# A change to a kernel

A Trainium2 kernel in raw Bass. Each change is traced through the code before it is run; then its result is given, and at the end why.

## The inputs

From the reference program:

~~~python
D_MODEL = 1024
BATCH = 1
SEQ = 256
DEPTH = 2
DEC_BATCH = 8
DEC_SEQ = 4
PAST_LEN = 1024
PAGE_SIZE = 128
N_A_LAYERS = DEPTH // 2
N_B_LAYERS = DEPTH - N_A_LAYERS
EPS = 1e-6
NEG = -1e30
CHUNK = 128
D_AV = 2 * D_MODEL
A_GROUPS = 8
A_GROUP_DIM = D_AV // A_GROUPS
HEAD_DIM = 64
WINDOWS = (128, 512, 2048)
DILATIONS = (1, 4, 16)
N_GROUPS_B = len(WINDOWS)
HPG = 4
N_HEADS_B = N_GROUPS_B * HPG
ATT_W = N_HEADS_B * HEAD_DIM
PEER_HEADS = 8
N_KEYS = 128
N_EXPERTS = N_KEYS * N_KEYS
D_QUERY = 256
D_HALF = D_QUERY // 2
PEER_TOPK = 16
PEER_BLOCK = 256
kernel_name = "yoco_gmlp_dilated_peer_step"
_drawn_inputs = setup_inputs
def setup_inputs(seed: int = 0) -> dict:
    key = jax.random.key(seed)
    ks = jax.random.split(key, 24)
    f32 = jnp.float32
    def nrm(k, shape, scale):
        return jax.random.normal(k, shape, f32) * scale
    def gain(k, shape):
        return 1.0 + 0.05 * jax.random.normal(k, shape, f32)
    lens = [min(w, PAST_LEN) for w in WINDOWS]
    return {
        'x_prompt': nrm(ks[0], (BATCH, SEQ, D_MODEL), 1.0),
        'x_sample': nrm(ks[1], (DEC_BATCH, DEC_SEQ, D_MODEL), 1.0),
        'cache_kv_w128': nrm(ks[2], (DEC_BATCH, lens[0], 2, HPG, HEAD_DIM), 1.0),
        'cache_kv_w512': nrm(ks[3], (DEC_BATCH, lens[1], 2, HPG, HEAD_DIM), 1.0),
        'cache_kv_w2048': nrm(ks[4], (DEC_BATCH, lens[2], 2, HPG, HEAD_DIM), 1.0),
        'a_norm': gain(ks[5], (N_A_LAYERS, D_MODEL)),
        'a_w_in': nrm(ks[6], (N_A_LAYERS, D_MODEL, 2 * D_AV), D_MODEL ** -0.5),
        'a_v_norm': gain(ks[7], (N_A_LAYERS, D_AV)),
        'a_w_s': nrm(ks[8], (N_A_LAYERS, A_GROUPS, CHUNK, CHUNK), 0.5 * CHUNK ** -0.5),
        'a_b_s': 1.0 + 0.1 * jax.random.normal(ks[9], (N_A_LAYERS, A_GROUPS, CHUNK), f32),
        'a_w_out': nrm(ks[10], (N_A_LAYERS, D_AV, D_MODEL), D_AV ** -0.5),
        'kv_norm': gain(ks[11], (D_MODEL,)),
        'w_kv': nrm(ks[12], (D_MODEL, 2 * ATT_W), D_MODEL ** -0.5),
        'b_norm': gain(ks[13], (N_B_LAYERS, D_MODEL)),
        'b_w_q': nrm(ks[14], (N_B_LAYERS, D_MODEL, ATT_W), D_MODEL ** -0.5),
        'b_w_o': nrm(ks[15], (N_B_LAYERS, ATT_W, D_MODEL), ATT_W ** -0.5),
        'ffn_norm': gain(ks[16], (DEPTH, D_MODEL)),
        'peer_w_q': nrm(ks[17], (DEPTH, D_MODEL, PEER_HEADS * D_QUERY), D_MODEL ** -0.5),
        'peer_sub_keys': nrm(ks[18], (DEPTH, 2, N_KEYS, D_HALF), D_HALF ** -0.5),
        'peer_u': nrm(ks[19], (DEPTH, N_EXPERTS, D_MODEL), D_MODEL ** -0.5),
        'peer_v': nrm(ks[20], (DEPTH, N_EXPERTS, D_MODEL), PEER_HEADS ** -0.5),
        'final_norm': gain(ks[21], (D_MODEL,)),
    }
def setup_inputs(seed=0):
    import zlib
    import numpy as np
    out = dict(_drawn_inputs(seed))
    spreads = {}
    factors = {'b_norm': 3.868}
    for name, (base, spread) in spreads.items():
        noise = np.random.default_rng([zlib.crc32(name.encode()), seed]).standard_normal(out[name].shape)
        drawn = base * np.exp(spread * noise) if base else spread * noise
        out[name] = __import__('jax').numpy.asarray(drawn.astype(out[name].dtype))
    for name, factor in factors.items():
        out[name] = (out[name] * factor).astype(out[name].dtype)
    return out
~~~

## The kernel

This version passes the check below. Parts that the changes do not touch are left out, as marked.

~~~python
from contextlib import ExitStack
import numpy as np
import concourse.bass as bass
from concourse import mybir
F32 = mybir.dt.float32
F16 = mybir.dt.float16
F32R = mybir.dt.float32r
U32 = mybir.dt.uint32
ACT = mybir.ActivationFunctionType
ALU = mybir.AluOpType
AXX = mybir.AxisListType.X
P = 128
D = 1024
DC = D // P
NPROMPT, NB, NS = 256, 8, 4
NSAMP = NB * NS
T = NPROMPT + NSAMP
TILES = [(0, 128), (128, 128), (256, 32)]
EPS = 1e-6
DAV = 2 * D
FC = DAV // P
AG = 8
# ... lines 23 to 26 left out
NK = 128
NQ = 4
EQ = NK // NQ
GT = 8
# ... lines 31 to 33 left out
WINDOWS_OF_GATES = [(0, 15), (3, 15), (0, 15), (0, 15)]
# ... lines 35 to 39 left out
NG, HPG, HD = 3, 4, 64
# ... lines 41 to 54 left out
NSC = SC_NEW + NG * NSAMP
TURNED = [1, 3, 7, 9, 10, 12, 13, 15]
SCOLS = sum(CK) + NG * NSAMP
BLK = 2048
R = 4
HBLK = BLK // 2
# ... lines 61 to 66 stand in the diff
          ("up", 3, None, (2, [], {h: [h] for h in range(8)})), ("down", 2, 3, None),
          ("down", 3, None, (3, [0, 1, 2], {0: [3], 1: [4, 5], 2: [6], 3: [7]}))]
BIG = -3.0e38
TO_ACT = [("v", 12), ("u", FC), ("s0", 9), ("U0", NK), ("kt", 4 * NB), ("s1", 9), ("U1", NK)]
TO_DVE = [("gate", FC), ("wo", DC), ("q0", HP), ("e0", 3), ("V0", NQ * DC),
          ("qb", AC), ("k", AC), ("sc", 2), ("ps", 24), ("ob", DC), ("q1", HP), ("e1", 3),
          ("V1", NQ * DC)]
MEAN_BANK = {1: 7, 2: 3, 3: 3, 4: 3, 5: 7}
def due(done, of, q):
    first, last = WINDOWS_OF_GATES[q]
    return min(GR, max(0, (16 * done - first * of) * GR // ((last - first) * of)))
def gated_after(q):
    out = {h: [] for h in range(EQ + 1)}
    for it in range(2):
# ... lines 81 to 87 left out
    at, out = 0, {}
# ... lines 89 to 92 left out
def build(nc, i, o):
    A0, D0 = starts(TO_ACT), starts(TO_DVE)
    with ExitStack() as ctx:
        def sem(name):
            return ctx.enter_context(nc.semaphore(name))
        cursor = {"at": (nc.sbuf_base + 31) // 32 * 32}
        def at_address(name, at, shape, dt=F32):
            return nc.alloc_sbuf_tensor_at(name, shape, dt, offset=at)
# ... lines 101 to 106 left out
        ring, ring_at = place("ring", [P, R, BLK])
        w_lo = at_address("w_lo", ring_at, [P, 2 * R, HBLK], F32R)
        wide, wide_at = place("wide", [P, 16 * T])
# ... lines 110 to 115 left out
        eh_hi = at_address("eh_hi", early_at, [P, DC, T], F32R)
        eh_lo = at_address("eh_lo", early_at + 4 * DC * T, [P, DC, T], F32R)
        ew_hi = at_address("ew_hi", early_at + 8 * DC * T, [P, HI_SLOTS, HBLK], F32R)
        C_lo = at_address("C_lo", big_at, [P, 2, EQ, T], F32R)
        stat, _ = place("stat", [P, 16])
# ... lines 121 to 129 left out
        hots, hots_at = place("hots", [P, 1664])
        work = at_address("work", hots_at, [P, 5632])
        C_hi, shared_at = place("C_hi", [P, EQ, T], F32R)
        cursor["at"] = hots_at + 4 * 5632
        hT, _ = place("hT", [P, DC, T])
# ... lines 135 to 138 left out
        cursor["at"] = max(cursor["at"], shared_at + 4 * EQ * T)
        assert cursor["at"] <= nc.sbuf_usable_end
        ps = ctx.enter_context(nc.psum_tensor("ps", [P, 8, 512], F32))
        def view(t, at, *shape, parts=P):
            n = int(np.prod(shape))
            v = t[0:parts, at:at + n]
            if len(shape) == 1:
                return v
            names = "abcd"[:len(shape)]
# ... lines 148 to 153 stand in the diff
        bss = view(big, DAV + AG * P, AG, NSAMP)
        wsp = view(big, 3328, AG, P)
        wss = view(big, 4352, AG, NSAMP)
        maskp = view(big, 4608, P)
        masks = view(big, 4736, NSAMP)
        iota = view(big, 15872, P)
# ... lines 160 to 162 left out
        S = view(big, EQ * T, HP, NK)
        cand = view(big, EQ * T + 2048, PH, TOP * TOP)
        eq = view(big, EQ * T + 4096, PH * TOP, TOP)
# ... lines 166 to 179 left out
        C = view(big, 0, 2, EQ, T)
# ... lines 181 to 194 left out
        PsN = view(wide, 4032, NG, NSAMP * HPG + 16)
# ... lines 196 to 203 left out
        gained_in_wide = squares_in_wide
        root_cols = warm[:, 5:8]
        hv = at_address("hv", hots_at, [P, DC, 2 * T], F32R)
        qn = slots[0:NSAMP].rearrange("p a b -> p (a b)")[:, 0:AW]
        landed = [sem(f"landed{r}") for r in range(R)]
        blocks_begun = sem("blocks_begun")
        x_loaded = [sem(f"x_loaded{k}") for k in range(NX)]
        consts_loaded, mix_loaded = sem("consts_loaded"), sem("mix_loaded")
        act_full, act_free = sem("act_full"), sem("act_free")
        dve_full, dve_free = sem("dve_full"), sem("dve_free")
        ones_set = sem("ones_set")
        x_ready = sem("x_ready")
# ... lines 216 to 221 stand in the diff
        hi_made, lo_made = sem("hi_made"), sem("lo_made")
        halves_begun = sem("halves_begun")
        ehi_made, elo_made, ehalves_begun = sem("ehi_made"), sem("elo_made"), sem("ehalves_begun")
        eh_hi_made, eh_lo_made = sem("eh_hi_made"), sem("eh_lo_made")
        h_hi_made, h_lo_made = sem("h_hi_made"), sem("h_lo_made")
        C_hi_made, C_lo_made = sem("C_hi_made"), sem("C_lo_made")
        sub_keys_loaded, sbias_loaded = sem("sub_keys_loaded"), sem("sbias_loaded")
        v_square, v_ready, ws_ready, ug_ready = sem("v_square"), sem("v_ready"), sem("ws_ready"), sem("ug_ready")
# ... lines 230 to 248 left out
        block = ctx.enter_context(nc.Block())
        @block.sync
        def _(sp):
# ... lines 252 to 255 left out
            for name in ("w_in_v", "w_in_u", "w_out", "peer_q0", "U0", "V0", "w_q", "w_k", "w_v",
# ... lines 257 to 260 left out
                if name.startswith("U"):
# ... lines 262 to 268 left out
                    for s, b0 in order:
                        with sp.Fori(0, per // R) as it:
                            for r in range(R):
                                sp.wait_ge(blocks_begun, it * R + (n + r - R + 2))
                                sp.dma_start(ring[:, r, :], s[it * R + (b0 + r)]).then_inc(landed[r], 16)
                        n += per
                    continue
                for b in range(src.shape[0]):
                    if n >= R:
                        sp.wait_ge(blocks_begun, n - R + 2)
                    sp.dma_start(ring[:, n % R, :], src[b]).then_inc(landed[n % R], 16)
                    n += 1
        @block.gpsimd
        def _(pool):
# ... lines 283 to 290 left out
            pool.dma_start(wsp, i["wsp"]).then_inc(mix_loaded, 16)
            pool.dma_start(wss[0:NSAMP], i["wss"]).then_inc(mix_loaded, 16)
            pool.dma_start(maskp, i["maskp"]).then_inc(mix_loaded, 16)
            pool.dma_start(masks[0:NSAMP], i["masks"]).then_inc(mix_loaded, 16)
            pool.wait_ge(v_ready, 1)
            pool.dma_start(o["a_v_prompt"], v[:, 1, :]).then_inc(av_saved, 16)
            pool.dma_start(o["a_v_sample"], v[0:NSAMP, 2, :]).then_inc(av_saved, 16)
# ... lines 298 to 309 left out
            pool.wait_ge(dve_free, D0["V0"] + 3 * DC)
# ... lines 311 to 321 left out
            pool.wait_ge(dve_free, D0["qb"] + AC)
            pool.memset(PsT[:, :, NSAMP * HPG:], 0.0).then_inc(pads_cleared, 1)
            pool.memset(PsN[:, :, NSAMP * HPG:], 0.0).then_inc(pads_cleared, 1)
            for b in range(NB):
                pool.wait_ge(act_free, A0["kt"] + 4 * (b + 1))
                load_cache(b, 1, vc_loaded)
            pool.wait_ge(dve_free, D0["k"] + AC)
# ... lines 329 to 331 left out
            pool.dma_start(o["v_sample"], av[0:NSAMP, 2, :]).then_inc(kv_saved, 16)
            for c in (0, DC // 2):
                pool.wait_ge(h_ready, 4 * DC + c + DC // 2)
                pool.dma_start(o["yT"][:, c:c + DC // 2, :], hT[:, c:c + DC // 2, :]).then_inc(out_done, 16)
# ... lines 336 to 339 left out
        def _(pe):
            state = {"block": 0, "half": 0}
            def arrived(n, i4=None, rounds=0):
                want = 16 * (n // R + 1)
                pe.wait_ge(landed[n % R], want if i4 is None else i4 * (16 * rounds) + want)
                return n % R
            def act_bank(stage, k):
                if k < 4:
                    if A0[stage] > 0:
                        pe.wait_ge(act_free, A0[stage])
                else:
                    pe.wait_ge(act_free, A0[stage] + k - 3)
                return k % 4
            def dve_bank(stage, k):
                if k < 4:
                    if D0[stage] > 0:
                        pe.wait_ge(dve_free, D0[stage])
                else:
                    pe.wait_ge(dve_free, D0[stage] + k - 3)
                return 4 + k % 4
            def mean_square(nth):
                if nth < 5:
                    pe.wait_ge(squares_added, nth)
                    pe.matmul(ps[:, MEAN_BANK[nth], 0:T], ones[:], rs[:, 1, :], start=True, stop=True).then_inc(mean_full, 1)
                    return
                src = hT
                for c in range(DC):
# ... lines 367 to 402 stand in the diff
                        pe.wait_ge(elo_made, e0 + h + 1 if it is None else it * 8 + (e0 + h + 1))
                        pe.wait_ge(dve_free, d0 + h - 3 if it is None else it * 8 + (d0 + h - 3))
                        for c in range(DC):
                            if it is None and h == 0:
                                pe.wait_ge(eh_lo_made, (layer + 1) * DC + c + 1)
                            at = slice(c * P, (c + 1) * P)
                            out = ps[:, 4 + h % 4, 0:T]
                            one = pe.matmul(out, ew_hi[:, h % HI_SLOTS, at], eh_hi[:, c, :], start=(c == 0), stop=False)
                            two = pe.matmul(out, ew_hi[:, h % HI_SLOTS, at], eh_lo[:, c, :], start=False, stop=False)
                            three = pe.matmul(out, w_lo[:, h % (2 * R), at], eh_hi[:, c, :],
                                              start=False, stop=(c == DC - 1))
                            if c == 0:
                                if h % 2 == 0:
                                    one.then_inc(blocks_begun, 1)
                                two.then_inc(ehalves_begun, 1)
                            if c == DC - 1:
                                three.then_inc(dve_full, 1)
                        if it is None and h == 1:
                            mean_square(2 + 2 * layer)
                eight(None)
# ... lines 423 to 431 left out
            for fg in range(4):
                if fg >= 2:
                    pe.wait_ge(act_free, 3 * (fg - 1))
                for hf in range(4):
                    n = 4 * fg + hf
                    pe.wait_ge(elo_made, n + 1)
                    for m, (t0, tn) in enumerate(TILES):
                        out = ps[0:tn, 3 * (fg % 2) + m, :]
                        for cc in range(2):
# ... lines 441 to 443 left out
                            at = slice(cc * 512, (cc + 1) * 512)
                            one = pe.matmul(out, value_weights(c, m, False), ew_hi[:, n % HI_SLOTS, at],
                                            start=(c == 0), stop=False)
                            two = pe.matmul(out, value_weights(c, m, False), w_lo[:, n % (2 * R), at],
                                            start=False, stop=False)
                            last = pe.matmul(out, value_weights(c, m, True), ew_hi[:, n % HI_SLOTS, at],
                                             start=False, stop=(c == DC - 1))
                            if m == 0 and cc == 0:
                                if n % 2 == 0:
                                    one.then_inc(blocks_begun, 1)
                                two.then_inc(ehalves_begun, 1)
                        if hf == 3:
                            last.then_inc(act_full, 1)
                    if n == 1:
                        mean_square(1)
                    if n == 3:
                        pe.wait_ge(root_made, 1)
                        for mm, (tt, tnn) in enumerate(TILES):
# ... lines 462 to 487 stand in the diff
                project_queries(layer)
                pe.wait_ge(dve_free, D0[f"q{layer}"] + HP)
                pe.wait_ge(sub_keys_loaded, 16 * (layer + 1))
                for m, (t0, tn) in enumerate(TILES):
                    for g4 in range(4):
                        if m < 2 or g4 == 0:
                            b = act_bank(f"s{layer}", 4 * m + g4)
                        rows = slice(0, P) if m < 2 else slice(32 * g4, 32 * g4 + tn)
                        for j in range(4):
                            hp = 4 * g4 + j
                            last = pe.matmul(ps[rows, b, j * NK:(j + 1) * NK], qT[:, hp, t0:t0 + tn],
                                             skT[:, layer, hp % 2, :], start=True, stop=True)
                        if m < 2 or g4 == 3:
                            last.then_inc(act_full, 1)
                def slot_transposes():
                    for m in range(3):
                        pe.wait_ge(slot_ready, layer + 1)
                        b = dve_bank(f"e{layer}", m)
# ... lines 506 to 513 left out
                        last.then_inc(dve_full, 1)
# ... lines 515 to 526 left out
                def up_whole(q):
                    n0 = state["block"]
                    k0 = A0[f"U{layer}"] + q * EQ
                    pe.wait_ge(act_free, A0[f"U{layer}"])
                    with pe.Fori(0, 2) as it:
                        for bl in range(8):
                            r = arrived(n0 + bl, it, 2)
                            for j in range(2 * bl, 2 * bl + 2):
                                pe.wait_ge(act_free, it * 16 + (k0 + j - 3))
                                for c in range(DC):
# ... lines 537 to 539 left out
                                    if c == 0 and j % 2 == 0:
                                        last.then_inc(blocks_begun, 1)
                                last.then_inc(act_full, 1)
                    state["block"] += EQ // 2
                def product(out, h, tile, hi, lo, start, stop):
                    at = slice(tile * P, (tile + 1) * P)
                    one = pe.matmul(out, w_hi[:, h % HI_SLOTS, at], hi, start=start, stop=False)
                    two = pe.matmul(out, w_hi[:, h % HI_SLOTS, at], lo, start=False, stop=False)
                    if tile == 0:
                        if h % 2 == 0:
                            one.then_inc(blocks_begun, 1)
                        two.then_inc(halves_begun, 1)
                    return pe.matmul(out, w_lo[:, h % (2 * R), at], hi, start=False, stop=stop)
                def up(q, gates=None):
                    h0 = state["half"]
                    k0 = A0[f"U{layer}"] + q * EQ
                    with pe.Fori(0, 2) as it:
                        for h in range(16):
                            pe.wait_ge(lo_made, it * 16 + (h0 + h + 1))
                            pe.wait_ge(act_free, it * 16 + (k0 + h - 3))
                            for c in range(DC):
                                last = product(ps[:, h % 4, 0:T], h, c, h_hi[:, c, :], h_lo[:, c, :],
                                               c == 0, c == DC - 1)
                                if c == DC - 1:
                                    last.then_inc(act_full, 1)
# ... lines 565 to 615 left out
            def key_products(b):
# ... lines 617 to 621 left out
                for g in (1, 2, 0):
                    n = CK[g] * CS[g]
                    for c in range(2):
                        dst = ps[c * 64:c * 64 + 64, 6, 0:512] if g == 1 else (
# ... lines 626 to 722 left out
            for fg in range(3):
                r = arrived(state["block"])
                for m, (t0, tn) in enumerate(TILES):
                    n = 3 * fg + m
                    if n < 2:
                        pe.wait_ge(act_free, A0["s1"])
                    else:
                        pe.wait_ge(values_free, n - 1)
                    for c in range(DC):
                        last = pe.matmul(ps[0:tn, n % 2, 0:256], hkv[:, c, t0:t0 + tn], ring[:, r, c * 256:(c + 1) * 256],
                                         start=(c == 0), stop=(c == DC - 1))
                        if m == 0 and c == 0:
                            last.then_inc(blocks_begun, 1)
# ... lines 736 to 786 left out
            for c in range(DC):
                b = dve_bank("ob", c)
                for f in range(AC):
                    k = c * AC + f
                    if k % 16 == 0:
                        r = arrived(state["block"])
                    last = pe.matmul(ps[:, b, 0:T], ring[:, r, (k % 16) * P:(k % 16 + 1) * P], hT[:, f, :],
                                     start=(f == 0), stop=(f == AC - 1))
                    if k % 16 == 0:
                        last.then_inc(blocks_begun, 1)
                        state["block"] += 1
# ... lines 798 to 804 stand in the diff
        def _(act):
            def full(stage, k):
                act.wait_ge(act_full, A0[stage] + k + 1)
                return k % 4
            def norm_part(nth, e0=None):
                if nth > 1:
                    act.wait_ge(x_ready, nth - 1)
                for k in range(NX):
                    if nth == 1:
                        act.wait_ge(x_loaded[k], 16)
                    piece = slice(k * DC // NX, (k + 1) * DC // NX)
                    dst = squares_in_wide if nth <= 2 else hT
                    act.activation(dst[:, piece, :], xT[:, piece, :], ACT.Square).then_inc(squares, 1)
                if e0 is not None:
                    early_upper(e0, HI_LEAD)
                act.activation(warm[:, nth - 1:nth], ones[:, 0:1], ACT.Sqrt)
                act.wait_ge(ms_ready, nth if nth == 1 else nth + 1)
                act.activation(rs[:, 1, :], rs[:, 0, :], ACT.Sqrt).then_inc(root_ready, 1)
            def early_upper(e0, k):
                bl = early_block[e0 // 16] + k // 2
                act.wait_ge(landed[bl % R], 16 * (bl // R + 1))
                if e0 + k >= HI_SLOTS:
# ... lines 827 to 838 stand in the diff
            act.wait_ge(ones_set, 1)
            for c in range(DC):
                act.wait_ge(gained, c + 1)
                act.activation(hv[:, c, 0:T], hT[:, c, :], ACT.Copy).then_inc(hv_hi_made, 1)
            for k in range(HI_LEAD):
                early_upper(0, k)
            norm_part(1, 0)
            for k in range(16):
                fg, hf = k // 4, k % 4
                if k:
                    early_upper((k + HI_LEAD) // 16 * 16, (k + HI_LEAD) % 16)
                if 6 <= k < 6 + DC:
                    early_h(k - 6)
                if hf == 3:
                    if fg == 0:
                        act.wait_ge(cols_ready, 1)
                    if fg == 3:
                        early_upper(16, HI_LEAD)
                    for m, (t0, tn) in enumerate(TILES):
                        act.wait_ge(act_full, 3 * fg + m + 1)
                        act.activation(v[0:tn, m, fg * 512:(fg + 1) * 512], ps[0:tn, 3 * (fg % 2) + m, :],
                                       ACT.Gelu_apprx_tanh, scale=root_cols[0:tn, m:m + 1]).then_inc(act_free, 1)
            act.wait_ge(act_free, A0["u"])
            act.wait_ge(moved, 1)
            for m, (t0, tn) in enumerate(TILES):
# ... lines 864 to 877 stand in the diff
                        early_upper(e0, c - 4)
                norm_part(2 + 2 * layer, e0)
                for k in range(HI_LEAD + 1, 16):
                    early_upper(e0, k)
                block0 = first_split_block[layer]
                def upper_part(k, it=None, per=16):
                    n = layer * SPLIT + k
                    bl = block0 + k // 2
                    want = 16 * (bl // R + 1)
                    act.wait_ge(landed[bl % R], want if it is None else it * (2 * per) + want)
                    if n >= HI_SLOTS or it is not None:
                        begun = n - HI_SLOTS + 2
                        act.wait_ge(halves_begun, begun if it is None else it * per + begun)
                    act.activation(w_hi[:, k % HI_SLOTS, :], ring[:, bl % R, (k % 2) * HBLK:(k % 2 + 1) * HBLK],
                                   ACT.Copy).then_inc(hi_made, 1)
                def gates_applied(q):
                    act.wait_ge(gate_free, (layer * NQ + q + 1) * NGG + CREDIT)
                    if q:
                        act.wait_ge(dve_full, D0[f"V{layer}"] + q * DC)
                def upper_C(q, pieces):
                    for e0, e1 in pieces:
                        act.activation(C_hi[:, e0:e1, :], C[:, q % 2, e0:e1, :], ACT.Copy).then_inc(C_hi_made, 1)
                def up(nth, q, split=None):
                    k0 = nth * EQ + HI_LEAD
                    u0 = A0[f"U{layer}"] + q * EQ
                    def step(h, it=None):
                        upper_part(k0 + h, it, 8)
                        act.wait_ge(act_full, u0 + h + 1 if it is None else it * 8 + (u0 + h + 1))
                        e = h if it is None else it * 8 + h
                        act.activation(C[:, q % 2, e, :], ps[:, h % 4, 0:T], ACT.Gelu_apprx_tanh).then_inc(act_free, 1)
# ... lines 908 to 935 left out
                for m in range(2):
                    for g4 in range(4):
                        b = full(f"s{layer}", 4 * m + g4)
                        act.activation(S2[:, m, g4 * 512:(g4 + 1) * 512], ps[:, b, :], ACT.Copy).then_inc(act_free, 1)
                b = full(f"s{layer}", 8)
                act.activation(Ssam.rearrange("p a b -> p (a b)"), ps[:, b, :], ACT.Copy).then_inc(act_free, 1)
                act.wait_ge(h_ready, (1 + 2 * layer) * DC + DC)
                act.activation(h_hi[:], hT[:], ACT.Copy).then_inc(h_hi_made, 1)
                k0 = A0[f"U{layer}"]
                with act.Fori(0, EQ // 8) as it:
                    for j in range(8):
                        act.wait_ge(act_full, it * 8 + (k0 + j + 1))
                        act.activation(C[:, 0, it * 8 + j, :], ps[:, j % 4, 0:T],
                                       ACT.Gelu_apprx_tanh).then_inc(act_free, 1)
# ... lines 950 to 1011 left out
            for n in range(9):
                fg, m = n // 3, n % 3
                tn = TILES[m][1]
# ... lines 1015 to 1019 left out
                if n:
                    u = n - 1
                    for half in range(u % 2 + 1):
                        b = turned_bank()
                        act.activation(PpT(u)[:, NG * half:NG * half + NG, :].rearrange("p a b -> p (a b)"),
                                       ps[:, b, 0:NG * P], ACT.Copy).then_inc(turned_free, 1)
# ... lines 1026 to 1031 left out
            for u in range(8):
# ... lines 1033 to 1035 left out
                dst = hT[row:row + HD, :, m * P:(m + 1) * P]
# ... lines 1037 to 1042 left out
        def _(dve):
# ... lines 1044 to 1047 left out
            def last_step():
                it = count["it"]
                dve.wait_ge(dstep, count["n"] if it is None else it * count["per"] + count["n"])
# ... lines 1051 to 1060 left out
            def full(stage, k):
                dve.wait_ge(dve_full, D0[stage] + k + 1)
# ... lines 1063 to 1067 left out
            def early_lower(e0, k):
                dve.wait_ge(ehi_made, e0 + k + 1)
                dve.tensor_tensor(w_lo[:, k % (2 * R), :], ring[:, k // 2 % R, k % 2 * HBLK:(k % 2 + 1) * HBLK],
                                  ew_hi[:, k % HI_SLOTS, :], ALU.subtract).then_inc(elo_made, 1)
            def norm(nth, e0=None):
# ... lines 1073 to 1078 left out
                if e0 is not None:
                    early_lower(e0, HI_LEAD)
                dve.wait_ge(mean_full, nth)
                dve.tensor_scalar(rs[:, 0, :], ps[:, MEAN_BANK[nth], 0:T], 1.0 / D, EPS, ALU.mult, ALU.add).then_inc(ms_ready, 1)
                dve.wait_ge(root_ready, nth if nth == 1 else nth + 1)
                link(dve.reciprocal(rs[:, 2, :], rs[:, 1, :]))
                if e0 is not None:
                    early_lower(e0, HI_LEAD + 1)
                newton(rs[:, 2, :], rs[:, 0, :], rs[:, 1, :])
            def early_lower_h(before, c, src=hT):
                dve.wait_ge(eh_hi_made, before + c + 1)
                dve.tensor_tensor(eh_lo[:, c, :], src[:, c, :], eh_hi[:, c, :], ALU.subtract).then_inc(eh_lo_made, 1)
            def scaled_chunk(gain, c, out=hT):
                dve.scalar_tensor_tensor(out=out[:, c, :], in0=xT[:, c, :], scalar=gains[:, gain, c:c + 1],
                                         in1=rs[:, 2, :], op0=ALU.mult, op1=ALU.mult).then_inc(h_ready, 1)
            def gained_chunk(gain, c, out):
# ... lines 1095 to 1100 stand in the diff
                        early_lower_h(before, c - 1, out)
                    dve.wait_ge(dve_free, D0[stage] + c + 1)
                    gained_chunk(gain, c, out)
                    if DC - 1 - HI_LEAD <= c < DC - 1:
                        early_lower(e0, c - (DC - 1 - HI_LEAD))
                dve.engine_nop().then_inc(x_ready, 1)
                early_lower_h(before, DC - 1, out)
            dve.memset(stat[:], 1.0).then_inc(moved, 1)
            dve.engine_nop().then_inc(gate_free, CREDIT)
            dve.wait_ge(consts_loaded, 16 * 3)
            def value_low(c):
                dve.wait_ge(hv_hi_made, c + 1)
                dve.tensor_tensor(hv[:, c, T + NSAMP:2 * T], hT[:, c, 0:NPROMPT], hv[:, c, 0:NPROMPT], ALU.subtract)
                dve.tensor_tensor(hv[:, c, T:T + NSAMP], hT[:, c, NPROMPT:T], hv[:, c, NPROMPT:T],
                                  ALU.subtract).then_inc(hv_lo_made, 1)
            for c in range(DC):
                if c % (DC // NX) == 0:
                    dve.wait_ge(x_loaded[c * NX // DC], 16)
                gained_chunk(0, c, hT)
# ... lines 1120 to 1123 left out
            for k in range(HI_LEAD):
                early_lower(0, k)
# ... lines 1126 to 1131 left out
            dve.tensor_copy(root_cols[0:NSAMP, 2:3], ps[0:NSAMP, 6, 2 * P:2 * P + 1]).then_inc(cols_ready, 1)
# ... lines 1133 to 1143 left out
            dve.tensor_tensor(wsp, wsp, maskp.unsqueeze(1).broadcast_to((P, AG, P)), ALU.mult)
            dve.tensor_tensor(wss[0:NSAMP], wss[0:NSAMP],
                              masks[0:NSAMP].unsqueeze(1).broadcast_to((NSAMP, AG, NSAMP)), ALU.mult).then_inc(ws_ready, 1)
            for k in range(HI_LEAD + 1):
                early_lower(16, k)
            dve.wait_ge(v_square, 1)
            dve.tensor_scalar(stat[:, 3:6], stat[:, 0:3], 1.0 / DAV, EPS, ALU.mult, ALU.add).then_inc(ms_ready, 1)
            early_lower(16, HI_LEAD + 1)
            dve.wait_ge(root_ready, 2)
            link(dve.reciprocal(stat[:, 9:12], stat[:, 6:9]))
            newton(stat[:, 9:12], stat[:, 3:6], stat[:, 12:15])
            for m, (t0, tn) in enumerate(TILES):
                last = dve.scalar_tensor_tensor(out=v[0:tn, m, :], in0=v[0:tn, m, :], scalar=stat[0:tn, 9 + m:10 + m],
                                                in1=vgain[0:tn], op0=ALU.mult, op1=ALU.mult)
# ... lines 1158 to 1169 stand in the diff
                link(dve.tensor_tensor(ps[:, b, NPROMPT:T], ps[:, b, NPROMPT:T], bss[:, g, :], ALU.add))
# ... lines 1171 to 1179 stand in the diff
                    dve.tensor_tensor(qT[:, c, :], ps[:, b, 0:T], rs[:, 2, :], ALU.mult).then_inc(dve_free, 1)
                    if 1 <= c < 16 - HI_LEAD - 1:
                        early_lower(e0, HI_LEAD + 1 + c)
                    if 4 <= c < 4 + DC:
                        scaled_chunk(1 if layer == 0 else 4, c - 4)
                def take_wait():
                    dve.memset(stat[:, 15:16], 0.0)
# ... lines 1187 to 1231 left out
                dve.wait_ge(act_free, A0[f"U{layer}"])
                route(2, Ssam, SH)
                dve.wait_ge(h_hi_made, layer + 1)
                dve.tensor_tensor(h_lo[:], hT[:], h_hi[:], ALU.subtract).then_inc(h_lo_made, 1)
# ... lines 1236 to 1248 left out
                def lower_part(n):
                    N = layer * SPLIT + n
                    dve.wait_ge(hi_made, N + 1)
                    dve.tensor_tensor(w_lo[:, n % (2 * R), :], ring[:, n // 2 % R, n % 2 * HBLK:(n % 2 + 1) * HBLK],
                                      w_hi[:, n % HI_SLOTS, :], ALU.subtract).then_inc(lo_made, 1)
# ... lines 1254 to 1285 left out
                def apply_gates(q, j):
                    dve.wait_ge(gate_full, (layer * NQ + q) * NGG + j + 1)
                    dst = C[:, q % 2, :, j * GT:(j + 1) * GT]
# ... lines 1289 to 1293 left out
                def lower_C(q, chunks):
                    for k in chunks:
                        e0, e1 = CCHUNKS[k]
# ... lines 1297 to 1303 left out
                for nth, (kind, q, gates, lows) in enumerate(STAGES):
# ... lines 1305 to 1312 left out
                    for h in range(EQ):
# ... lines 1314 to 1320 left out
                        if kind == "down" and h % 4 == 3:
                            add_output(q, h // 4)
                            if layer == 0 and q == NQ - 1:
                                dve.wait_ge(dve_free, D0["V0"] + q * DC + h // 4 + 1)
# ... lines 1325 to 1328 left out
                dve.wait_ge(dve_free, D0[f"V{layer}"] + NQ * DC)
# ... lines 1330 to 1339 left out
            for n in range(AC):
                dve.wait_ge(dve_full, D0["k"] + n + 1)
                dve.tensor_copy(ak[:, n, :], ps[:, 4 + n % 2, 0:T]).then_inc(dve_free, 1)
            dve.wait_ge(sbias_loaded, 16)
            dve.wait_ge(dve_full, D0["sc"] + 2)
# ... lines 1345 to 1356 left out
            dve.wait_ge(dve_free, D0["ps"])
            link(dve.reduce_max(stat[:, 9:10], Ss, AXX))
            dve.tensor_scalar(stat[:, 9:10], stat[:, 9:10], -1.0, None, ALU.mult).then_inc(sm_in, 1)
            dve.wait_ge(dist_loaded, 16)
            def unit_scores(u):
# ... lines 1362 to 1365 left out
                dve.wait_ge(dve_full, D0["ps"] + 3 * u + 3)
# ... lines 1367 to 1370 left out
                dve.wait_ge(dve_free, D0["ps"] + 3 * u + 3)
# ... lines 1372 to 1376 left out
            link(dve.reciprocal(stat[:, 10:11], stat[:, 10:11]))
            dve.tensor_scalar(Ss, Ss, stat[:, 10:11], None, ALU.mult).then_inc(sm_out, 1)
            for u in range(8):
# ... lines 1380 to 1382 left out
                total = stat[:, 12 + 2 * m:13 + 2 * m]
# ... lines 1384 to 1387 left out
            for n in range(2 * NG):
                half, g = n // NG, n % NG
                for pr in range(2):
                    turned = ps[:, (2, 3, 7)[n // 2], n % 2 * 256 + pr * P:n % 2 * 256 + (pr + 1) * P].rearrange(
                        "p (b r) -> p b r", b=4)
                    for j in range(2):
                        rows, at = slice(j * HD, (j + 1) * HD), NS * (2 * pr + j)
                        last = dve.tensor_copy(
                            hT[rows, 2 * g + pr, NPROMPT + 16 * half:NPROMPT + 16 * half + 16].rearrange(
# ... lines 1397 to 1403 stand in the diff
                scaled_chunk(5, c)
def _lhs_blocks(w):
    m = w.shape[1] // 256
    return w.reshape(8, 128, m, 2, 128).transpose(2, 1, 3, 0, 4).reshape(m, 128, 2048)
def _constants():
# ... lines 1409 to 1413 left out
    for g, (w, d) in enumerate(zip(WINDOWS, DILS)):
# ... lines 1415 to 1434 left out
def _layout(a):
# ... lines 1436 to 1446 left out
    i["wss"] = np.tile(ws[:, :4, :4].transpose(2, 0, 1), (8, 1, 8))
# ... lines 1448 to 1484 left out
~~~

## The check

Each version is built for the chip and then run in the instruction-level simulator with its race detector on. The run must end, and the outputs must be finite and agree with the reference within bounds. A version can fail by a data race, a semaphore race, a deadlock, NaN or inf, wrong values, a read of memory that it has not written, or a refusal by the build. The simulator fills memory that was never written with NaN and refuses most reads of bytes that still belong to an earlier tile.

## Change 1, to the kernel above

~~~diff
--- before.py
+++ after.py
@@ -61,6 +61,7 @@
 HI_SLOTS = 4
 HI_LEAD, LO_LEAD = 3, 2
 SPLIT = 7 * EQ
+GATE_LAG = 7
 CCHUNKS = [(0, 1), (1, 3), (3, 6), (6, 10), (10, 14), (14, 19), (19, 25), (25, 32)]
 STAGES = [("up", 1, 0, None), ("down", 0, 1, (0, [0, 1, 2], {0: [3], 1: [4, 5], 2: [6], 3: [7]})),
           ("up", 2, None, (1, [], {h: [h] for h in range(8)})), ("down", 1, 2, None),
@@ -148,6 +149,8 @@
             return v.rearrange(f"p ({' '.join(names)}) -> p {' '.join(names)}",
                                **{c: s for c, s in zip(names, shape)})
         uT = view(wide, 0, FC, T)
+        ug_hi = at_address("ug_hi", hots_at, [P, FC, T], F32R)
+        ug_lo = at_address("ug_lo", wide_at, [P, FC, T], F32R)
         v = view(mid, 0, 3, DAV)
         vgain = view(big, 0, DAV)
         bsp = view(big, DAV, AG, P)
@@ -216,6 +219,7 @@
         squares = sem("squares")
         ms_ready, root_ready = sem("ms_ready"), sem("root_ready")
         h_ready, gained = sem("h_ready"), sem("gained")
+        ug_hi_made, ug_lo_made = sem("ug_hi_made"), sem("ug_lo_made")
         hv_hi_made, hv_lo_made = sem("hv_hi_made"), sem("hv_lo_made")
         mean_full, squares_added = sem("mean_full"), sem("squares_added")
         root_made, root_turned, cols_ready = sem("root_made"), sem("root_turned"), sem("cols_ready")
@@ -367,36 +371,43 @@
                     pe.wait_ge(squares, (nth - 1) * NX + c * NX // DC + 1)
                     last = pe.matmul(ps[:, MEAN_BANK[nth], 0:T], ones[:], src[:, c, :], start=(c == 0), stop=(c == DC - 1))
                 last.then_inc(mean_full, 1)
-            def project_split(stage, e0, fresh):
-                def eight(it):
-                    for h in range(8):
-                        pe.wait_ge(elo_made, e0 + h + 1 if it is None else it * 8 + (e0 + h + 1))
-                        if it is None and h < 4:
-                            pe.wait_ge(act_free, A0[stage] - 3 if h < 3 else A0[stage] - 2)
-                        else:
-                            free = A0[stage] + h - 3
-                            pe.wait_ge(act_free, free if it is None else it * 8 + free)
-                        for c in range(DC):
-                            if it is None and h == 0:
-                                pe.wait_ge(eh_lo_made, fresh + c + 1)
-                            at = slice(c * P, (c + 1) * P)
-                            out = ps[:, h % 4, 0:T]
-                            one = pe.matmul(out, ew_hi[:, h % HI_SLOTS, at], eh_hi[:, c, :], start=(c == 0), stop=False)
-                            two = pe.matmul(out, ew_hi[:, h % HI_SLOTS, at], eh_lo[:, c, :], start=False, stop=False)
-                            three = pe.matmul(out, w_lo[:, h % (2 * R), at], eh_hi[:, c, :],
-                                              start=False, stop=(c == DC - 1))
-                            if c == 0:
-                                if h % 2 == 0:
-                                    one.then_inc(blocks_begun, 1)
-                                two.then_inc(ehalves_begun, 1)
-                            if c == DC - 1:
-                                three.then_inc(act_full, 1)
-                eight(None)
-                with pe.Fori(1, 2) as it:
-                    eight(it)
+            def mixer_gate(c):
+                b = dve_bank("gate", c)
+                g = c * P // 256
+                for m, (t0, tn) in enumerate(TILES):
+                    w = wsp[:, g, :] if m < 2 else wss[0:NSAMP, g, :]
+                    last = pe.matmul(ps[:, b, t0:t0 + tn], v[0:tn, m, c * P:(c + 1) * P], w, start=True, stop=True)
+                last.then_inc(dve_full, 1)
+            def mixer_u():
+                for h in range(16):
+                    pe.wait_ge(elo_made, 16 + h + 1)
+                    if h < 4:
+                        pe.wait_ge(act_free, A0["u"] - 3 if h < 3 else A0["u"] - 2)
+                    else:
+                        pe.wait_ge(act_free, A0["u"] + h - 3)
+                    for c in range(DC):
+                        if h == 0:
+                            pe.wait_ge(eh_lo_made, c + 1)
+                        at = slice(c * P, (c + 1) * P)
+                        out = ps[:, h % 4, 0:T]
+                        one = pe.matmul(out, ew_hi[:, h % HI_SLOTS, at], eh_hi[:, c, :], start=(c == 0), stop=False)
+                        two = pe.matmul(out, ew_hi[:, h % HI_SLOTS, at], eh_lo[:, c, :], start=False, stop=False)
+                        three = pe.matmul(out, w_lo[:, h % (2 * R), at], eh_hi[:, c, :],
+                                          start=False, stop=(c == DC - 1))
+                        if c == 0:
+                            if h % 2 == 0:
+                                one.then_inc(blocks_begun, 1)
+                            two.then_inc(ehalves_begun, 1)
+                    three.then_inc(act_full, 1)
+                    if h == GATE_LAG:
+                        pe.wait_ge(v_ready, 1)
+                        pe.wait_ge(ws_ready, 1)
+                        pe.wait_ge(act_free, A0["u"])
+                    if h >= GATE_LAG:
+                        mixer_gate(h - GATE_LAG)
                 state["block"] += 8
             def project_queries(layer):
-                e0, d0 = 16 * (layer + 2), D0[f"q{layer}"]
+                e0, d0 = 16 * (layer + 3), D0[f"q{layer}"]
                 pe.wait_ge(act_free, A0[f"s{layer}"])
                 def eight(it):
                     for h in range(8):
@@ -462,26 +473,26 @@
                             last = pe.transpose(ps[0:tnn, 6, mm * P:(mm + 1) * P], rs[:, 2, tt:tt + tnn], ident[:])
                         last.then_inc(root_turned, 1)
             state["block"] += 8
-            project_split("u", 16, 0)
-            pe.wait_ge(v_ready, 1)
-            pe.wait_ge(ws_ready, 1)
-            for c in range(FC):
-                b = dve_bank("gate", c)
-                g = c * P // 256
-                for m, (t0, tn) in enumerate(TILES):
-                    w = wsp[:, g, :] if m < 2 else wss[0:NSAMP, g, :]
-                    last = pe.matmul(ps[:, b, t0:t0 + tn], v[0:tn, m, c * P:(c + 1) * P], w, start=True, stop=True)
-                last.then_inc(dve_full, 1)
+            mixer_u()
+            for c in range(16 - GATE_LAG, FC):
+                mixer_gate(c)
             for c in range(DC):
-                r = arrived(state["block"])
                 b = dve_bank("wo", c)
-                for f in range(FC):
-                    if c == 0:
-                        pe.wait_ge(ug_ready, f + 1)
-                    last = pe.matmul(ps[:, b, 0:T], ring[:, r, f * P:(f + 1) * P], uT[:, f, :],
-                                     start=(f == 0), stop=(f == FC - 1))
-                    if f == 0:
-                        last.then_inc(blocks_begun, 1)
+                for n in range(2 * c, 2 * c + 2):
+                    pe.wait_ge(elo_made, 32 + n + 1)
+                    for k in range(8):
+                        f = n % 2 * 8 + k
+                        if c == 0:
+                            pe.wait_ge(ug_lo_made, f + 1)
+                        at = slice(k * P, (k + 1) * P)
+                        out = ps[:, b, 0:T]
+                        one = pe.matmul(out, ew_hi[:, n % HI_SLOTS, at], ug_hi[:, f, :], start=(f == 0), stop=False)
+                        two = pe.matmul(out, ew_hi[:, n % HI_SLOTS, at], ug_lo[:, f, :], start=False, stop=False)
+                        last = pe.matmul(out, w_lo[:, n % (2 * R), at], ug_hi[:, f, :], start=False, stop=(f == FC - 1))
+                        if k == 0:
+                            if n % 2 == 0:
+                                one.then_inc(blocks_begun, 1)
+                            two.then_inc(ehalves_begun, 1)
                 last.then_inc(dve_full, 1)
                 state["block"] += 1
             def peer(layer):
@@ -798,7 +809,7 @@
                 last.then_inc(dve_full, 1)
             peer(1)
             mean_square(5)
-        early_block = [0, 8, 8 + 8 + DC, 8 + 8 + DC + 8 + 8 * EQ // 2 + 12]
+        early_block = [0, 8, 8 + 8, 8 + 8 + DC, 8 + 8 + DC + 8 + 8 * EQ // 2 + 12]
         first_split_block = [8 + 8 + DC + 8 + EQ // 2]
         first_split_block.append(first_split_block[0] + SPLIT // 2 + 3 + 3 + 3 + 3 + 8 + EQ // 2)
         @block.scalar
@@ -827,12 +838,6 @@
                     act.wait_ge(ehalves_begun, e0 + k - HI_SLOTS + 2)
                 act.activation(ew_hi[:, k % HI_SLOTS, :], ring[:, bl % R, (k % 2) * HBLK:(k % 2 + 1) * HBLK],
                                ACT.Copy).then_inc(ehi_made, 1)
-            def early_outputs(stage, e0, dst, function, first=0, last=16):
-                for c in range(first, last):
-                    if HI_LEAD < c + HI_LEAD < 16:
-                        early_upper(e0, c + HI_LEAD)
-                    act.wait_ge(act_full, A0[stage] + c + 1)
-                    act.activation(dst[:, c, :], ps[:, c % 4, 0:T], function).then_inc(act_free, 1)
             def early_h(c):
                 act.wait_ge(h_ready, c + 1)
                 act.activation(eh_hi[:, c, :], hT[:, c, :], ACT.Copy).then_inc(eh_hi_made, 1)
@@ -864,14 +869,29 @@
                 junk = work[0:tn, m * DAV:(m + 1) * DAV] if m < 2 else view(big, 16384, DAV, parts=tn)
                 last = act.activation(junk, v[0:tn, m, :], ACT.Square, accum_out=stat[0:tn, m:m + 1])
             last.then_inc(v_square, 1)
-            early_outputs("u", 16, uT, ACT.Gelu_apprx_tanh, 0, 2)
-            act.wait_ge(ms_ready, 2)
-            act.activation(stat[:, 6:9], stat[:, 3:6], ACT.Sqrt).then_inc(root_ready, 1)
-            early_outputs("u", 16, uT, ACT.Gelu_apprx_tanh, 2)
+            def gated_high(c):
+                act.wait_ge(ug_ready, c + 1)
+                act.activation(ug_hi[:, c, :], uT[:, c, :], ACT.Copy).then_inc(ug_hi_made, 1)
+            for c in range(FC):
+                if c == 2:
+                    act.wait_ge(ms_ready, 2)
+                    act.activation(stat[:, 6:9], stat[:, 3:6], ACT.Sqrt).then_inc(root_ready, 1)
+                if c:
+                    early_upper((16 + c + HI_LEAD) // 16 * 16, (c + HI_LEAD) % 16)
+                act.wait_ge(act_full, A0["u"] + c + 1)
+                act.activation(uT[:, c, :], ps[:, c % 4, 0:T], ACT.Gelu_apprx_tanh).then_inc(act_free, 1)
+                if c > GATE_LAG:
+                    gated_high(c - GATE_LAG - 1)
+            for c in range(FC - GATE_LAG - 1, FC):
+                gated_high(c)
+            early_upper(32, HI_LEAD)
             def peer(layer):
-                e0 = 16 * (layer + 2)
+                e0 = 16 * (layer + 3)
                 src = hT if layer == 0 else gained_in_wide
                 for c in range(DC):
+                    if layer == 0:
+                        for k in range(4 + 2 * c, min(6 + 2 * c, 16)):
+                            early_upper(32, k)
                     act.wait_ge(gained, (1 + 2 * layer) * DC + c + 1)
                     act.activation(eh_hi[:, c, :], src[:, c, :], ACT.Copy).then_inc(eh_hi_made, 1)
                     if 4 <= c < 4 + HI_LEAD:
@@ -1095,6 +1115,9 @@
                 dve.tensor_scalar(out[:, c, :], xT[:, c, :], gains[:, gain, c:c + 1], None, ALU.mult).then_inc(gained, 1)
             def add_chunks(stage, gain, before, out, e0):
                 for c in range(DC):
+                    if stage == "wo":
+                        for k in range(4 + 2 * c, min(6 + 2 * c, 16)):
+                            early_lower(32, k)
                     b = full(stage, c)
                     dve.tensor_tensor(xT[:, c, :], xT[:, c, :], ps[:, b, 0:T], ALU.add).then_inc(dve_free, 1)
                     if c:
@@ -1158,12 +1181,10 @@
                 if m == 2:
                     last.then_inc(v_ready, 1)
                 early_lower(16, HI_LEAD + 2 + m)
-            for k in range(HI_LEAD + 5, 16):
-                early_lower(16, k)
-            dve.wait_ge(act_free, A0["s0"])
-            for c in range(FC):
+            def gated(c):
                 b = full("gate", c)
                 g = c * P // 256
+                dve.wait_ge(act_free, A0["u"] + c + 1)
                 dve.tensor_tensor(ps[:, b, 0:NPROMPT].rearrange("p (m t) -> p m t", m=2),
                                   ps[:, b, 0:NPROMPT].rearrange("p (m t) -> p m t", m=2),
                                   bsp[:, g:g + 1, :].broadcast_to((P, 2, P)), ALU.add)
@@ -1171,9 +1192,24 @@
                 dve.tensor_tensor(uT[:, c, :], uT[:, c, :], ps[:, b, 0:T], ALU.mult).then_inc(dve_free, 1)
                 dve.wait_ge(dve_free, D0["gate"] + c + 1)
                 dve.engine_nop().then_inc(ug_ready, 1)
-            add_chunks("wo", 1, DC, hT, 32)
+            def gated_low(c):
+                dve.wait_ge(ug_hi_made, c + 1)
+                dve.tensor_tensor(ug_lo[:, c, :], uT[:, c, :], ug_hi[:, c, :], ALU.subtract).then_inc(ug_lo_made, 1)
+            for k in range(HI_LEAD + 5, 16):
+                early_lower(16, k)
+                gated(k - HI_LEAD - 5)
+            for c in range(16 - HI_LEAD - 5, FC):
+                early = c - (16 - HI_LEAD - 5)
+                if early < HI_LEAD:
+                    early_lower(32, early)
+                gated(c)
+                gated_low(early)
+            for c in range(8, FC):
+                gated_low(c)
+            early_lower(32, HI_LEAD)
+            add_chunks("wo", 1, DC, hT, 48)
             def peer(layer):
-                e0 = 16 * (layer + 2)
+                e0 = 16 * (layer + 3)
                 norm(2 + 2 * layer, e0)
                 for c in range(HP):
                     b = full(f"q{layer}", c)
@@ -1397,7 +1433,7 @@
                                 "p (b t) -> p b t", b=4), turned[rows, :, at:at + NS])
             last.then_inc(samples_out, 1)
             dve.wait_ge(kv_saved, 16 * 3)
-            add_chunks("ob", 4, 2 * DC, gained_in_wide, 48)
+            add_chunks("ob", 4, 2 * DC, gained_in_wide, 64)
             peer(1)
             norm(5)
             for c in range(DC):
~~~

### Trace

1. Hunks in order.
- `GATE_LAG = 7`.
- `ug_hi` at `hots_at`, `ug_lo` at `wide_at` (over `uT`); semaphores `ug_hi_made`, `ug_lo_made`.
- PE: `project_split` becomes `mixer_u` with interleaved `mixer_gate` (u banks 0-3, gate banks 4-7); `e0` of the queries is now `16 * (layer + 3)`.
- PE: w_out becomes split halves, waiting on `elo_made` 32+n+1 and `ug_lo_made`.
- `early_block` gains an entry.
- ACT: `early_outputs` goes; `gated_high` and `early_upper(32, k)` arrive, the latter partly inside `peer(0)`.
- DVE: `early_lower(32, k)` in `add_chunks("wo")`; `gated`, `gated_low`; e0 arguments 48 and 64.

2. Does `ug_hi` fit? 16·288·4 = 18432 bytes from `hots_at`. `work` reserves 22528 there and `hT` starts after it. `hv` lies on the same bytes; its PE readers finished before `act_full` 12, which ACT waited for. The Square junk in `work` precedes `v_square`. DVE waits that before v_ready, and `gated_high` waits on `ug_ready`, later still. This closes for the printed users.

3. Is `ug_lo` over `uT` sound? ACT reads `uT[:, c]` and raises `ug_hi_made`. DVE waits c+1 and then subtracts in place, same index to same index. PE waits `ug_lo_made` f+1 while c == 0, and later c need no more. `squares_in_wide` for norm 2 waits `x_ready` 1, which follows every `full("wo", c)`. Closed.

4. Can u and gate deadlock? At h = 7 PE waits `v_ready`. DVE reaches it after lowers 4, 5, 6 of e0 = 16, whose uppers ACT makes at c = 1, 2, 3, and `root_ready` 2 comes at c = 2. PE has already begun h = 0..7 as far as lowers allow.
- `gated(0)` follows lower 8; gate 0 follows h = 7, which needs elo 24 (lower 7).
- Middle: ACT c = 9 makes upper 12 on ehalves 26, so h = 9 begun, elo 26, lower 9, upper 9 at c = 6.
- Last: ACT c = 15 makes upper(32, 2) on ehalves 32, h = 15 begun.
- Upper(32, 3) needs 33, wo half 0, which needs elo 33 and `ug_lo_made` 1, both earlier on DVE.
No cycle.

5. Banks: the last v round (fg = 3) uses 3, 4, 5. Gates 4-7 begin after `act_free >= A0["u"]` = 12, and ACT passed `cols_ready` before those, so DVE is done with bank 6; its read of bank 7 precedes `v_ready`. u banks keep the old waits. Closed.

6. Block bases: 0, 8, 16, 24, 24+8+128+12 = 172, all multiples of R = 4, so `ring[:, k // 2 % R]` agrees with `bl % R`. w_out half n = 2c + (0 or 1) holds f 0-7 or 8-15. `blocks_begun` still rises once per block. Closed.

7. The counters `ehi_made` and `elo_made` assume that halves are made in the order of e0+k. Does wo followed by the queries keep that order? ACT `peer(0)` runs, per c, `early_upper(32, k)` for k in `range(4 + 2 * c, min(6 + 2 * c, 16))`, and after `eh_hi`, `if 4 <= c < 4 + HI_LEAD: ... early_upper(e0, c - 4)` with e0 = 48.
- c = 0: 4, 5. c = 3: 10, 11.
- c = 4: (32,12), (32,13), then (48,0).
- c = 5: (32,14), (32,15), then (48,1).
`ehi_made` is therefore 46 after (32,13), 47 after (48,0), 48 after (32,14) and 49 after (32,15). The order is broken: (48,0) is counted as half 46.

8. DVE does the same. `add_chunks`, `stage == "wo"`, c = 4: lowers (32,12), (32,13), elo 45, 46. After `gained_chunk`, `DC - 1 - HI_LEAD` = 4 <= 4, so `early_lower(48, 0)`. It waits `ehi_made` 49 and raises `elo_made` to 47. Only at c = 5 come (32,14), (32,15), raising 48 and 49.

9. Does this hang first? DVE waits for 49.
- ACT (48,0) waits ehalves 48-4+2 = 46, wo half 13 begun. PE needs elo 46 (there since the start of c = 4) and bank wait `D0["wo"]` + 3, met.
- Block 24 loads on `blocks_begun` 22, block 21 begun, met.
- ACT (32,14) waits ehalves 44 and (32,15) waits 45, both met; block 23 loads on `blocks_begun` 21.
So 49 arrives and DVE moves on. No hang here.

10. Does DVE read `ew_hi` too early for (32,14)? Its wait is 47, which (48,0) meets, but DVE has already waited for 49 in `early_lower(48, 0)`, so ACT's write of slot 2 is complete. The DVE side closes by that earlier wait.

11. Does PE? For wo half n = 14 (output 7) it waits `elo_made >= 32 + 14 + 1` = 47, plus `dve_bank("wo", 7)`, `dve_free` `D0["wo"]` + 4, met when DVE finished c = 3. The 47th increment is lower(48,0), not lower(32,14). PE then reads `w_lo[:, 14 % 8 = 6, at]`, while DVE writes `w_lo[:, 6, :]` in lower(32,14), whose increment is the 48th. Could another wait order them?
- The `ug_lo_made` waits exist only for c == 0.
- `ehalves_begun` points the other way.
- PE has no other wait before n = 14. Half 15 waits 48, the completion of (32,14), and its own lower is the 49th, so it is uncovered too.
The write at slot 6 and the read of it are unordered.

12. How certain is it? Lower(48,0) always precedes lower(32,14) in DVE's program order, and the increment that releases PE is always that one. The Trainium skill's architecture page says that engines run in parallel and order themselves only through semaphores, so nothing on PE's queue holds it for DVE's next instruction. Both sides name the same SBUF bytes under `w_lo`, one writing in place over the ring.

13. Weighing: the u/gate interleave, `ug_lo` over `uT`, the banks and the block bases are ordered by the printed waits. The fault is the crossed order of wo halves 14 and 15 against query half 0. Each counter has one incrementing engine in a fixed order, so this is less a semaphore race than a wait that covers the wrong write. The expected first report is a data race on `w_lo` slot 6 between DVE's subtract and PE's matmul. Raw upper weights used there would also disturb output 7, but the detector should meet the race first.

Verdict before the run: it fails with a data race (chance of passing: 4 in 100).

### Result

The version read memory that it had not written, or went out of bounds.

~~~text
RuntimeError: Attempt to read data for sbuf tensor w_lo_51 (id: 8) accessed memory that's potentially conflicting with
  - ring_50 (line 101, 
~~~

## Trying a fix

Steps 7 and 11 found this fault. `w_lo_51` is most likely wo half 14's slot 6: the 47th `elo_made` comes from lower(48, 0), so PE reads bytes still belonging to `ring_50` (line 101, its allocation). Query lead halves must follow wo half 15 on ACT and DVE.

~~~diff
--- before.py
+++ after.py
@@ -895,6 +895,6 @@
                     act.wait_ge(gained, (1 + 2 * layer) * DC + c + 1)
                     act.activation(eh_hi[:, c, :], src[:, c, :], ACT.Copy).then_inc(eh_hi_made, 1)
-                    if 4 <= c < 4 + HI_LEAD:
-                        early_upper(e0, c - 4)
+                    if DC - HI_LEAD <= c:
+                        early_upper(e0, c - (DC - HI_LEAD))
                 norm_part(2 + 2 * layer, e0)
                 for k in range(HI_LEAD + 1, 16):
@@ -1125,6 +1125,6 @@
                     dve.wait_ge(dve_free, D0[stage] + c + 1)
                     gained_chunk(gain, c, out)
-                    if DC - 1 - HI_LEAD <= c < DC - 1:
-                        early_lower(e0, c - (DC - 1 - HI_LEAD))
+                    if DC - HI_LEAD <= c:
+                        early_lower(e0, c - (DC - HI_LEAD))
                 dve.engine_nop().then_inc(x_ready, 1)
                 early_lower_h(before, DC - 1, out)
~~~

Query lead halves now come at c = 5, 6, 7, after wo halves 14 and 15, so counts 47 and 48 name those halves. Their uppers wait for `ehalves_begun` 46, 47 and 48, all reachable from wo lowers already made; upper(48, 3) still follows in the norm. Layer 1 only shifts by one chunk and waits for finished halves. No memory or increment is added. A second fault in left-out overlays remains the main risk. Chance of passing: 84 in 100.

The patched version passed the check.

The run confirms that the reordered halves pass the whole check, though the patched version was not run on a chip. It cures the fault. It gives up one chunk of the query halves' head start. Layer 1 shifts too, though "ob" has no split stream to cross, and no run tested that shift alone. The first try's "(line 101, its allocation)" fits the print: after the change line 101 is the `alloc_sbuf_tensor_at` call in `at_address`. No other place needs mending.

## Why change 1 failed

The rule comes from the code: `ehi_made` and `elo_made` name a half by its count alone, so both engines must make halves in numerical order across every seam. Before the change w_out was not split, and its blocks raised neither counter. The query halves followed the u halves directly, with nothing to cross.

A chip could be harmed: the Trainium skill's architecture overview orders engines only through semaphores, and raw weights in place of the residual would roughly double that product.

The trace in hindsight. Steps 7, 8 and 11 found the real cause. Step 13 went wrong in naming the report: "the detector should meet the race first". It assumed, without checking, that PE's read would be met as an unordered pair.

The printed code puts `w_lo` at `ring_at` under another name, and the check refuses bytes that still belong to an earlier tile. A read that comes before the subtract is therefore refused at once. The order of waits leaned that way: (48,0) on ACT waits `ehalves_begun` 46, so w_out half 13 has begun before DVE's subtract of (48,0) can release half 14. The subtract that readies slot 6 comes only after that, while PE has just two matmuls to issue in half 14 before it reads the slot.

Step 13's "Raw upper weights" is also loose: the slot holds the whole unsplit weights. The patched version leaves these waits alone and changes only the order of the halves.

To carry over. When a change adds a stream to a running counter such as `elo_made`, list the increments in program order across the seam to the next stream. If the late operand aliases a differently named DMA buffer, expect an ownership refusal when the reader can arrive first.
